# A change to a kernel

A Trainium2 kernel in raw Bass. Each change is traced through the code before it is run; then its result is given, and at the end why.

## The inputs

From the reference program:

~~~python
D_MODEL = 1024
BATCH = 1
SEQ = 256
DEPTH = 1
RNN_WIDTH = 1024
RNN_BLOCKS = 16
RNN_BLOCK_DIM = RNN_WIDTH // RNN_BLOCKS
CONV_WIDTH = 4
LRU_C = 8.0
N_HEADS = 8
HEAD_DIM = 128
ATTN_WIDTH = N_HEADS * HEAD_DIM
ROPE_DIM = HEAD_DIM // 4
ROPE_THETA = 500000.0
MOBA_BLOCK = 256
MOBA_TOPK = 3
Q_CHUNK = 256
N_EXPERTS = 32
TOP_K = 4
D_EXPERT = 1024
SWIGLU_LIMIT = 7.0
SWIGLU_ALPHA = 1.702
EXPERT_ROWS = 256
EPS = 1e-6
NEG = -1e30
kernel_name = 'hybrid_rglru_moba_moe'
_drawn_inputs = setup_inputs
def setup_inputs(seed: int = 0) -> dict:
    key = jax.random.key(seed)
    ks = jax.random.split(key, 21)
    f32 = jnp.float32
    def nrm(k, shape, scale):
        return jax.random.normal(k, shape, f32) * scale
    in_cols = 2 * RNN_WIDTH + 3 * ATTN_WIDTH + 2 * D_MODEL
    u = jax.random.uniform(ks[9], (DEPTH, RNN_WIDTH), f32, minval=0.9, maxval=0.999)
    s_lam = u ** (1.0 / LRU_C)
    return {
        'x': nrm(ks[0], (BATCH, SEQ, D_MODEL), 1.0),
        'norm_mix_g': 1.0 + nrm(ks[1], (DEPTH, D_MODEL), 0.02),
        'w_in': nrm(ks[2], (DEPTH, D_MODEL, in_cols), D_MODEL ** -0.5),
        'conv_w': nrm(ks[3], (DEPTH, CONV_WIDTH, RNN_WIDTH), CONV_WIDTH ** -0.5),
        'conv_b': nrm(ks[4], (DEPTH, RNN_WIDTH), 0.01),
        'lru_wx': nrm(ks[5], (DEPTH, RNN_BLOCKS, RNN_BLOCK_DIM, RNN_BLOCK_DIM), RNN_BLOCK_DIM ** -0.5),
        'lru_bx': nrm(ks[6], (DEPTH, RNN_WIDTH), 0.01),
        'lru_wa': nrm(ks[7], (DEPTH, RNN_BLOCKS, RNN_BLOCK_DIM, RNN_BLOCK_DIM), RNN_BLOCK_DIM ** -0.5),
        'lru_ba': nrm(ks[8], (DEPTH, RNN_WIDTH), 0.01),
        'lru_a_param': jnp.log(s_lam) - jnp.log1p(-s_lam),
        'w_proj_rnn': nrm(ks[10], (DEPTH, RNN_WIDTH, D_MODEL), RNN_WIDTH ** -0.5),
        'w_proj_attn': nrm(ks[11], (DEPTH, ATTN_WIDTH, D_MODEL), ATTN_WIDTH ** -0.5),
        'w_out': nrm(ks[12], (DEPTH, D_MODEL, D_MODEL), D_MODEL ** -0.5),
        'norm_ffn_g': 1.0 + nrm(ks[13], (DEPTH, D_MODEL), 0.02),
        'router_w': nrm(ks[14], (DEPTH, D_MODEL, N_EXPERTS), D_MODEL ** -0.5),
        'router_b': nrm(ks[15], (DEPTH, N_EXPERTS), 0.01),
        'expert_w_gu': nrm(ks[16], (DEPTH, N_EXPERTS, D_MODEL, 2 * D_EXPERT), D_MODEL ** -0.5),
        'expert_b_gu': nrm(ks[17], (DEPTH, N_EXPERTS, 2 * D_EXPERT), 0.01),
        'expert_w_down': nrm(ks[18], (DEPTH, N_EXPERTS, D_EXPERT, D_MODEL), D_EXPERT ** -0.5),
        'expert_b_down': nrm(ks[19], (DEPTH, N_EXPERTS, D_MODEL), 0.01),
        'norm_final_g': 1.0 + nrm(ks[20], (D_MODEL,), 0.02),
    }
def setup_inputs(seed=0):
    import zlib
    import numpy as np
    out = dict(_drawn_inputs(seed))
    spreads = {}
    factors = {'lru_bx': 21.683,
     'lru_ba': 34.255,
     'expert_b_gu': 8.0,
     'expert_b_down': 8.0,
     'norm_final_g': 8.727,
     'router_b': 2.706}
    for name, (base, spread) in spreads.items():
        noise = np.random.default_rng([zlib.crc32(name.encode()), seed]).standard_normal(out[name].shape)
        drawn = base * np.exp(spread * noise) if base else spread * noise
        out[name] = __import__('jax').numpy.asarray(drawn.astype(out[name].dtype))
    for name, factor in factors.items():
        out[name] = (out[name] * factor).astype(out[name].dtype)
    return out
~~~

## The kernel

This version passes the check below. Parts that the changes do not touch are left out, as marked.

~~~python
from contextlib import ExitStack
import numpy as np
import concourse.bass as bass
from concourse import mybir
D = 1024
T = 256
P = 128
KT = D // P
TT = T // P
H = 8
N_E = 32
TOP_K = 4
SLOTS = 64
# ... lines 14 to 16 left out
EPS = 1e-6
NEG = -1e30
ROPE = 32
# ... lines 20 to 28 left out
PIECES = 4
LOW, HIGH = -3.0e38, 3.0e38
V_GMIX, V_CONVW, V_CONVB, V_BX, V_BA, V_AP, V_GFFN, V_GROW, N_VEC = 0, 1, 5, 6, 7, 8, 9, 10, 11
GU_RUN = 4
DN_RUN = 4
def program(nc, x, vecs, rope, w_in, lru_wx, lru_wa, w_proj_rnn, w_proj_attn, w_out,
            router_w, router_b, w_gu, b_gu, w_down, b_down, norm_final_g, out):
    f32, f32r, bf16, i32 = mybir.dt.float32, mybir.dt.float32r, mybir.dt.bfloat16, mybir.dt.int32
    ALU, ACT, AX = mybir.AluOpType, mybir.ActivationFunctionType, mybir.AxisListType
# ... lines 38 to 40 left out
    with ctx:
        def sb(name, shape, dt=f32):
            return ctx.enter_context(nc.sbuf_tensor(name, shape, dt))
        def sem(name):
            return ctx.enter_context(nc.semaphore(name))
# ... lines 46 to 48 left out
        def at(name, kb, shape, dt=f32):
            return nc.alloc_sbuf_tensor_at(name, shape, dt, offset=slab0 + int(kb * KB))
        land = [at(f"land{i}", 16 * i, [P, KT, 512]) for i in range(LAND)]
        w_hi = at("w_hi", 32, [P, PIECES, KT, P], f32r)
        w_lo = at("w_lo", 48, [P, PIECES, KT, P], f32r)
        w_hi_rows = at("w_hi_rows", 32, [P, PIECES, 2, 512], f32r)
        w_lo_rows = at("w_lo_rows", 48, [P, PIECES, 2, 512], f32r)
# ... lines 56 to 71 left out
        mix_hi, mix_lo = at("mix_hi", 168, [P, KT, T], f32r), at("mix_lo", 176, [P, KT, T], f32r)
        x1T, hn = at("x1T", 184, [P, KT, T]), at("hn", 168, [P, TT, D])
# ... lines 74 to 76 left out
        sq_out = at("sq_out", 192, [P, TT, D], bf16)
        x_sb = at("x_sb", 160, [P, TT, D])
        gu = [[at(f"gu{par}_{m}", 96 * par + 32 * m, [P, GU_RUN, 2 * D]) for m in range(2)] for par in range(2)]
        dn = [at(f"dn{h}", 64 + 16 * h, [P, DN_RUN, D]) for h in range(2)]
        gfin = at("gfin", 160, [P, D])
        actT = at("actT", 164, [P, 4, P])
        y_sb = at("y_sb", 166, [P, 512])
        g1, l1, act_s = (at(n, 168 + 2 * i, [P, 512]) for i, n in enumerate(("g1", "l1", "act_s")))
        wT = [at(f"wT{i}", 174 + i, [P, T]) for i in range(2)]
# ... lines 86 to 92 stand in the diff
        squares = at("squares", 184, [P, TT, D], bf16)
        fin = at("fin", 188, [P, TT, D])
        part = [at(f"part{i}", 184 + 4 * i, [P, TT, D], bf16) for i in range(3)]
# ... lines 96 to 105 stand in the diff
        vec = sb("vec", [P, N_VEC, KT])
        rw = sb("rw", [P, KT, N_E])
        rbb = sb("rbb", [P, N_E])
        ident = sb("ident", [P, P])
        tri = sb("tri", [P, P], bf16)
        ones = sb("ones", [P, P], bf16)
        iota = sb("iota", [P, SLOTS])
        ident4 = sb("ident4", [P, N_E + 1])
        stat = sb("stat", [P, 72])
        ss, rstd = stat[:, 0:2], stat[:, 2:4]
        ss2, rstd2 = stat[:, 4:6], stat[:, 6:8]
        ss3, rstd3 = stat[:, 8:10], stat[:, 10:12]
        negm, gsum, rsum = stat[:, 12:14], stat[:, 14:16], stat[:, 16:18]
# ... lines 119 to 124 left out
        spu = stat[:, 48:56]
        sp2 = stat[:, 56:64]
        ss2p = stat[:, 64:68].rearrange("p (t n) -> p t n", t=TT)
        cnt_i = sb("cnt_i", [1, 1], i32)
        ps = ctx.enter_context(nc.psum_tensor("ps", [P, 8, 512], f32))
        hn_rows = hn[:, :, :].rearrange("q t (k p) -> q t k p", k=KT)
        x_rows = x_sb[:, :, :].rearrange("q t (p k) -> q t k p", k=KT)
        def by_rows(t):
            return t.rearrange("q (j p) -> q j p", j=DN_RUN)
# ... lines 134 to 140 stand in the diff
        gu_landed = [[sem(f"gu_landed{p}_{m}") for m in range(2)] for p in range(2)]
        early_landed = [[sem(f"early_landed{p}_{m}") for m in range(4)] for p in range(2)]
        dn_landed = [sem(f"dn_landed{h}") for h in range(2)]
        (vec_landed, rope_landed, wx_landed, wa_landed, b4_landed, rw_landed, rbb_landed,
         bdn_landed, gfin_landed, out_landed) = (sem(n + "_landed") for n in (
             "vec", "rope", "wx", "wa", "b4", "rw", "rbb", "bdn", "gfin", "out"))
        rot_landed = [sem("rotq_landed"), sem("rotk_landed")]
        consts_ready, bd_zeroed, pool_step = sem("consts_ready"), sem("bd_zeroed"), sem("pool_step")
        iota_ready, zrow_ready = sem("iota_ready"), sem("zrow_ready")
        bias_ready, dve_step = sem("bias_ready"), sem("dve_step")
        ss_ready, var_ready, sd_ready, xs_ready = (sem(n) for n in ("ss_ready", "var_ready", "sd_ready", "xs_ready"))
        xT_filled, xT_ready = sem("xT_filled"), sem("xT_ready")
        xT_hi = sem("xT_hi")
        ss1_ready, xs1_ready = sem("ss1_ready"), sem("xs1_ready")
        absap_ready, expap_ready, cc_ready = sem("absap_ready"), sem("expap_ready"), sem("cc_ready")
        xc_ready, rope_done = sem("xc_ready"), sem("rope_done")
        gates_filled, gates_read, tanh_done, a_ready = (sem(n) for n in (
            "gates_filled", "gates_read", "tanh_done", "a_ready"))
        zsig_ready, sxc_ready, a2_ready, m2_ready, mult_ready, gelu_ready, hg_ready, hghi_ready, hglo_ready = (
            sem(n) for n in ("zsig_ready", "sxc_ready", "a2_ready", "m2_ready", "mult_ready", "gelu_ready",
                             "hg_ready", "hghi_ready", "hglo_ready"))
        s_filled, negmax_ready, p_exp, p_ready = (sem(n) for n in (
            "s_filled", "negmax_ready", "p_exp", "p_ready"))
        pT_filled, pT_ready, o_filled, ohi_ready, o_ready = (sem(n) for n in (
            "pT_filled", "pT_ready", "o_filled", "ohi_ready", "o_ready"))
        mixr_done, mixsum_ready, mixT_filled, mixhi_ready, mix_ready = (sem(n) for n in (
            "mixr_done", "mixsum_ready", "mixT_filled", "mixhi_ready", "mix_ready"))
        first_half = sem("first_half")
        x1_ready, ss2_ready, var2_ready, sd2_ready, rstd2_ready, hn_ready = (sem(n) for n in (
            "x1_ready", "ss2_ready", "var2_ready", "sd2_ready", "rstd2_ready", "hn_ready"))
        x1T_filled, x1T_ready, x1T_last, rw_scaled, sel0_ready = (sem(n) for n in (
            "x1T_filled", "x1T_ready", "x1T_last", "rw_scaled", "sel0_ready"))
        part0_ready, rest_ready, part1_ready, parts_ready = (sem(n) for n in (
            "part0_ready", "rest_ready", "part1_ready", "parts_ready"))
        lg_filled, negm_ready, ex_ready, mask_ready, pos_filled, pos_ready = (sem(n) for n in (
            "lg_filled", "negm_ready", "ex_ready", "mask_ready", "pos_filled", "pos_ready"))
        gates_ready, count_ready, gT_filled, gT_ready, y_opened = (sem(n) for n in (
            "gates_ready", "count_ready", "gT_filled", "gT_ready", "y_opened"))
        sel_ready, gathered, xg_ready = sem("sel_ready"), sem("gathered"), sem("xg_ready")
        gu_used, dn_used, gu_read = sem("gu_used"), sem("dn_used"), sem("gu_read")
        wT_filled, wT_ready, glu_ready, sig_ready, t_ready, act_ready = (sem(n) for n in (
            "wT_filled", "wT_ready", "glu_ready", "sig_ready", "t_ready", "act_ready"))
        actT_filled, actT_ready, y_ready = sem("actT_filled"), sem("actT_ready"), sem("y_ready")
        added, held = sem("added"), sem("held")
        last_landed = [sem(f"last_landed{i}") for i in range(4)]
        moe_done, ss3_ready, sd3_ready, fin_ready = (sem(n) for n in (
# ... lines 187 to 189 left out
        def most_rows(eng):
            eng.wait_ge(count_ready, 1)
# ... lines 192 to 210 left out
        def _(sp):
            for t in range(TT):
                sp.dma_start(x_sb[:, t, :], x[0, t * P:(t + 1) * P, :]).then_inc(x_landed[t], 16)
# ... lines 214 to 324 left out
        def _(pool):
            steps = [0]
            def link(ins):
                steps[0] += 1
                ins.then_inc(pool_step, 1)
                pool.wait_ge(pool_step, steps[0])
# ... lines 331 to 346 left out
            for q in range(4):
                ins = pool.affine_select(out=ident4[:, :], in_=ident4[:, :], compare_op=ALU.not_equal, fill=1.0,
# ... lines 349 to 357 left out
        def _(pe):
            mm = nc.tensor.matmul
# ... lines 360 to 387 left out
            def by_rows_of(h, bank, src_hi, src_lo, mixing=False, between=None):
                for c in range(2):
                    q = 2 * h + c
                    p = q % PIECES
                    ks = (2 * p, 2 * p + 1)
# ... lines 393 to 396 left out
                    def times_hi(t, src):
                        rows = slice(t * P, (t + 1) * P)
# ... lines 399 to 401 left out
                    def times_lo(t):
                        rows = slice(t * P, (t + 1) * P)
# ... lines 404 to 416 left out
                    elif end:
                        for t in range(TT):
# ... lines 419 to 423 left out
                            if t == 0 and h >= 32:
                                last.then_inc(first_half, 1)
                    else:
# ... lines 427 to 429 left out
                        pe.wait_ge(lo_ready, q + 1)
# ... lines 431 to 434 left out
                last.then_inc(filled, 1)
            def lru_gates(j):
# ... lines 437 to 444 left out
                mm(ps[:, b, T:2 * T], wa_bd[:, j, :], xc[:, j, :], start=True, stop=True).then_inc(gates_filled, 1)
# ... lines 446 to 451 left out
            def scores(i):
# ... lines 453 to 459 left out
                mm(ps[:, 4 + i % 2, P:384], q[:, P:T], k, start=True, stop=True).then_inc(s_filled, 1)
# ... lines 461 to 468 left out
            def times_v(i):
# ... lines 470 to 478 left out
                mm(o[:, P:T], v1, pT[i % 2][:, T:384], start=False, stop=True).then_inc(o_filled, 1)
            for h in range(16, 20):
# ... lines 481 to 485 left out
                by_rows_of(h, h // 2 % 2 * 2, x_hi, x_lo)
            for i in range(H):
# ... lines 488 to 490 left out
                by_rows_of(h, h // 2 % 2 * 2, x_hi, x_lo)
# ... lines 492 to 497 left out
            for h in range(28, 32):
                if h % 2 == 0:
                    pe.wait_ge(evicted, h + 2)
                by_rows_of(h, h // 2 % 2 * 2, hg_hi, hg_lo)
                if h == 28:
                    times_v(H - 1)
            def turn_mix(b):
                pe.wait_ge(mixr_done, 4)
                pe.wait_ge(mixsum_ready, 2 * b + 2)
                for j in (2 * b, 2 * b + 1):
                    for c in range(2):
                        for t in range(TT):
                            last = nc.tensor.transpose(ps[:, j, c * T + t * P:c * T + (t + 1) * P],
                                                       z_ga[:, t, (2 * j + c) * P:(2 * j + c + 1) * P], ident[:, :])
                    last.then_inc(mixT_filled, 1)
            pe.wait_ge(o_ready, H)
            for h in range(32, 36):
                by_rows_of(h, 4 + h // 2 % 2 * 2, o_hi, o_lo)
# ... lines 516 to 559 stand in the diff
            mm(ps[:, 7, 64:96], ones[:, :], maskb[:, 0, :], start=True, stop=False)
            mm(ps[:, 7, 64:96], ones[:, :], maskb[:, 1, :], start=False, stop=True).then_inc(pos_filled, 1)
            keep_clock(3, 3)
            def gather(buf, bank=6):
                for k in range(KT):
                    for n, (t, q) in enumerate((t, q) for t in range(TT) for q in range(3)):
# ... lines 566 to 584 stand in the diff
                    last = nc.tensor.transpose(ps[:, 7, t * P:(t + 1) * P], gates4[:, t], ident[:, :])
                last.then_inc(gT_filled, 1)
                pe.wait_ge(gT_ready, 1)
                pe.wait_ge(bdn_landed, 64)
                for q in range(4):
                    t, rows = q // 2, slice(32 * q, 32 * q + 32)
                    mm(ps[:, q, :], gT4[rows, t * P:(t + 1) * P], bdn4[rows, :], start=False, stop=False)
            def combine(par, t, y=y_sb, stop=False):
                for h in range(2):
                    last = mm(ps[:, 2 * t + h, :], wT[par][64 * h:64 * h + 64, t * P:(t + 1) * P],
# ... lines 595 to 615 stand in the diff
                        for c in range(2):
                            for h in range(2):
                                last = mm(ps[64 * h:64 * h + 64, 4 + c, :], xg[:, k * SLOTS:(k + 1) * SLOTS],
# ... lines 619 to 624 stand in the diff
                for t in range(TT):
                    last = nc.tensor.transpose(ps[:, bank, t * P:(t + 1) * P], sel_g[par][:, t, :], ident[:, :])
                last.then_inc(wT_filled, 1)
            def turn_act(E, par):
                pe.wait_ge(act_ready, E + (par + 1))
                for j in range(4):
                    last = nc.tensor.transpose(ps[:, 7, j * P:(j + 1) * P], act_s[:, j * P:(j + 1) * P], ident[:, :])
                last.then_inc(actT_filled, 1)
            def down(half, bank=6, src=actT, js=range(DN_RUN), dn=dn):
                for j in js:
                    for h in range(2):
                        last = mm(ps[64 * h:64 * h + 64, bank, :], src[:, j, half * SLOTS:(half + 1) * SLOTS],
                                  dn[half][:, j, h * HALF:(h + 1) * HALF],
                                  start=half == 0 and j == 0, stop=half == 1 and j == DN_RUN - 1)
                return last
            def expert(E, X, par, meanwhile=None, first=False, at_once=False, early=0):
                up(E, X, par, first, early, at_once)
                turn_weights(X, par)
                pe.wait_ge(sel_ready, X + (par + 2))
                if not first:
# ... lines 645 to 649 left out
                elif at_once:
                    keep_clock(7, 5)
                if not (first or at_once):
                    combine(1 - par, 0)
                turn_act(E, par)
                if first or at_once:
# ... lines 656 to 659 left out
                pe.wait_ge(xg_ready, X + (par + 2))
                for half in range(2):
                    pe.wait_ge(dn_landed[half], 16 * E + 16 * (par + 1) - 16 * at_once)
                    down(half).then_inc(dn_used, 1)
# ... lines 664 to 667 left out
            def step(E, par, first=False):
# ... lines 669 to 673 left out
                if not first:
                    for half in range(2):
                        pe.wait_ge(dn_landed[half], 16 * (E + par))
                        down(half).then_inc(dn_used, 1)
                pe.wait_ge(gu_read, E + (par + 2))
                turn_weights(E, par, 5)
                pe.wait_ge(xg_ready, E + (par + 2))
# ... lines 681 to 684 left out
            def last_step():
# ... lines 686 to 691 left out
                pe.wait_ge(gu_read, e + 2)
# ... lines 693 to 740 left out
        def _(act):
# ... lines 742 to 785 left out
            for k in range(KT):
                if k % 2 == 0:
                    act.wait_ge(xT_filled, k // 2 + 1)
                A(x_hi[:, k, :], ps[:, 4 + k // 2, (k % 2) * T:(k % 2 + 1) * T], ACT.Copy,
                  scale=vec[:, V_GMIX, k:k + 1]).then_inc(xT_hi, 1)
# ... lines 791 to 799 left out
            def swap_rope(i, z):
                act.wait_ge(evicted, 4 + 12 + 4 * i)
                for half in range(2):
                    act.dma_start(rot[i][16 * half:16 * half + 16, :, :],
                                  z[16 * (1 - half):16 * (1 - half) + 16, :, :]).then_inc(rot_landed[i], 16)
# ... lines 805 to 813 left out
            for h in range(9, 11):
                turn(h)
                for j in range(4 * (h - 9), 4 * (h - 9) + 4):
                    A(th[:, j, :], sa[:, j, :], ACT.Tanh, scale=cpos[:, j:j + 1]).then_inc(tanh_done, 1)
            act.wait_ge(tanh_done, KT)
            for h in range(11, 13):
# ... lines 820 to 822 left out
                for j in range(4 * (h - 11), 4 * (h - 11) + 4):
                    A(sa[:, j, :], sa[:, j, :], ACT.Exp, scale=cneg[:, j:j + 1]).then_inc(a_ready, 1)
# ... lines 825 to 830 left out
            A(th[:, :, :], th[:, :, :], ACT.Sqrt).then_inc(mult_ready, 1)
# ... lines 832 to 846 left out
            def keep_pT(i):
# ... lines 848 to 850 left out
                A(pT[i % 2][:, :], ps[:, 6, 0:384], ACT.Copy).then_inc(pT_ready, 1)
            def keep_o(i):
                act.wait_ge(o_filled, i + 1)
                A(o_hi[:, i, :], ps[:, 7, 0:T], ACT.Copy).then_inc(ohi_ready, 1)
            exps(0)
            for i in range(1, H + 1):
# ... lines 857 to 862 left out
                if i == 1:
                    act.wait_ge(hg_ready, 1)
                    A(hg_hi[:, :, :], z_gate[:, :, :], ACT.Copy).then_inc(hghi_ready, 1)
# ... lines 866 to 870 left out
            def keep_mix(j):
                act.wait_ge(mixT_filled, j + 1)
                A(mix_hi[:, 2 * j:2 * j + 2, :], ps[:, j, :].rearrange("p (c t) -> p c t", c=2),
                  ACT.Copy).then_inc(mixhi_ready, 1)
# ... lines 875 to 883 left out
            def square(n, t, columns):
                A(sq_out[:, t, columns], x_sb[:, t, columns], ACT.Square,
                  accum_out=ss2p[:, t, n:n + 1]).then_inc(ss2_ready, 1)
            def keep_x1T(n):
                act.wait_ge(x1T_filled, n + 1)
                A(x1T[:, 2 * n:2 * n + 2, :], ps[:, n, :].rearrange("p (c t) -> p c t", c=2),
                  ACT.Copy).then_inc(x1T_ready, 1)
            A(spare, spare, ACT.Sqrt)
            for t in range(TT):
                act.wait_ge(x1_ready, t + 1)
# ... lines 894 to 910 stand in the diff
            for t in range(TT):
                act.wait_ge(rest_ready, t + 1)
                A(part[1][:, t, :], hn[:, t, :], ACT.Copy).then_inc(part1_ready, 1)
            A(spare, spare, ACT.Sigmoid)
            def expert(E, par, meanwhile=None):
                act.wait_ge(wT_filled, E + (par + 1))
                A(wT[par][:, :], ps[:, 7, 0:T], ACT.Copy).then_inc(wT_ready, 1)
                act.wait_ge(glu_ready, E + (par + 1))
                A(act_s[:, :], g1[:, :], ACT.Sigmoid, scale=ALPHA).then_inc(sig_ready, 1)
# ... lines 920 to 922 left out
                A(y_sb[:, :], ps[:, 6, :], ACT.Copy).then_inc(y_ready, 1)
            def keep_gates():
                act.wait_ge(gT_filled, 1)
                A(gT4[:, :], ps[:, 7, 0:T], ACT.Copy).then_inc(gT_ready, 1)
# ... lines 927 to 932 left out
            def step(E, par, first=False):
                act.wait_ge(glu_ready, E + (par + 1))
                A(act_s[:, :], g1[:, :], ACT.Sigmoid, scale=ALPHA).then_inc(sig_ready, 1)
                if not first:
                    act.wait_ge(dn_used, 2 * E + 2 * par)
                    A(y_sb[:, :], ps[:, 6, :], ACT.Copy).then_inc(y_ready, 1)
                act.wait_ge(wT_filled, E + (par + 1))
                A(wT[par][:, :], ps[:, 5, 0:T], ACT.Copy).then_inc(wT_ready, 1)
            step(STEPS, 0, first=True)
# ... lines 942 to 948 left out
            A(act_s[:, :], g1[:, :], ACT.Sigmoid, scale=ALPHA).then_inc(sig_ready, 1)
            act.wait_ge(wT_filled, E + 2)
            A(wT[1][:, :], ps[:, 5, 0:T], ACT.Copy).then_inc(wT_ready, 1)
            act.wait_ge(dn_used, 2 * (E + 1))
            A(y_sb[:, :], ps[:, 6, :], ACT.Copy).then_inc(y_ready, 1)
            act.wait_ge(dn_used, 2 * (E + 2))
            A(y_last[:, :], ps[:, 4, :], ACT.Copy).then_inc(y_ready, 1)
# ... lines 956 to 962 left out
            for t in range(TT):
# ... lines 964 to 967 left out
                A(rstd3[:, t:t + 1], ss3[:, t:t + 1], ACT.Sqrt, scale=1.0 / D, bias=eps).then_inc(sd3_ready, 1)
# ... lines 969 to 971 left out
        def _(dve):
            V = nc.vector
            steps = [0]
            def link(ins):
                steps[0] += 1
                ins.then_inc(dve_step, 1)
                dve.wait_ge(dve_step, steps[0])
            def rsqrt_mean(total, r, t, summed, var):
                dve.wait_ge(summed, t + 1)
                V.tensor_scalar(r[:, t:t + 1], total[:, t:t + 1], 1.0 / D, EPS, ALU.mult, ALU.add).then_inc(var, 1)
# ... lines 982 to 991 left out
            V.reciprocal(rstd, rstd).then_inc(var_ready, 1)
            dve.wait_ge(var_ready, 1)
            V.tensor_scalar(xs[:, 0, :], x_sb[:, 0, :], rstd[:, 0:1], None, ALU.mult).then_inc(xs_ready, 1)
# ... lines 995 to 998 left out
            def split_lo(q):
                dve.wait_ge(hi_ready, q + 1)
# ... lines 1001 to 1024 left out
            def conv(j):
# ... lines 1026 to 1032 left out
                for back in (1, 2, 3):
                    ins = V.scalar_tensor_tensor(out=xc[:, j, back:T], in0=z[:, 0:T - back],
# ... lines 1035 to 1056 left out
            def scan(js):
                for j in js:
                    ins = V.tensor_tensor_scan(out=xc[:, j, :], data0=sa[:, j, :], data1=sx[:, j, :], initial=0.0,
# ... lines 1060 to 1143 left out
            def bank(b):
                return ps[:, b, :].rearrange("p (c t) -> p c t", c=2)
            dve.wait_ge(zsig_ready, 1)
            for b in range(2):
                split_both(30 + 2 * b)
                split_both(31 + 2 * b)
                dve.wait_ge(filled, 28 + 2 * b + 2)
# ... lines 1151 to 1153 left out
            def add_attention(b):
                for t in range(TT):
                    if t == 0:
                        dve.wait_ge(first_half, b + 1)
                    else:
                        dve.wait_ge(filled, 32 + 2 * b + 2)
                    z = z_ga[:, t, 512 * b:512 * b + 512]
                    link(V.tensor_tensor(z, z, ps[:, 4 + 2 * b + t, :], ALU.mult))
                    V.tensor_tensor(z, z, z_gr[:, t, 512 * b:512 * b + 512], ALU.add).then_inc(mixsum_ready, 1)
            def leave_mix(j):
                dve.wait_ge(mixhi_ready, j + 1)
                V.tensor_tensor(mix_lo[:, 2 * j:2 * j + 2, :], bank(j), mix_hi[:, 2 * j:2 * j + 2, :].bitcast(f32),
                                ALU.subtract).then_inc(mix_ready, 1)
# ... lines 1167 to 1173 left out
            split_both(36)
            add_attention(1)
            split_lo(2 * 37)
            leave_mix(2)
            leave_mix(3)
            split_lo(2 * 37 + 1)
            split_both(38)
            dve.wait_ge(filled, 38)
            for t in range(TT):
# ... lines 1183 to 1225 stand in the diff
                                   scalar=1.0, in1=mask[:, :, :], op0=ALU.add, op1=ALU.mult).then_inc(pos_ready, 1)
# ... lines 1227 to 1247 stand in the diff
                                          iota[:, :].unsqueeze(1).to_broadcast([P, 2, SLOTS]),
                                          pos[:, t, ds(e, 1)], gates[:, t, ds(e, 1)], ALU.is_equal, ALU.mult)
                ins.then_inc(sel_ready, 1)
            def build(e, buf):
                V.tensor_copy(bsel[buf][:, :], ident4[:, ds(e, 1)].to_broadcast([P, SLOTS]))
                for t in range(TT):
                    V.tensor_scalar(sel[buf][:, t, :], iota[:, :], pos[:, t, ds(e, 1)], None, ALU.is_equal)
                weigh(buf, e)
            V.memset(stat[:, 30:31], 0.0).then_inc(gu_read, 1)
            def take_tokens(bank=6):
                V.tensor_tensor(xg[:, :].rearrange("p (k s) -> p k s", k=KT),
# ... lines 1259 to 1273 stand in the diff
            for t in range(TT):
                dve.wait_ge(part1_ready, t + 1)
                V.tensor_tensor(part[2][:, t, :], hn[:, t, :], part[1][:, t, :], ALU.subtract).then_inc(parts_ready, 1)
            dve.wait_ge(parts_ready, TT)
            def activation(E, par):
                dve.wait_ge(gu_used, 4 * E + 4 * (par + 1))
                V.tensor_scalar(by_rows(g1[:, :]), by_columns(ps[:, 4, :]), LIMIT, None, ALU.min).then_inc(glu_ready, 1)
                V.tensor_scalar(by_rows(l1[:, :]), by_columns(ps[:, 5, :]), LIMIT, -LIMIT, ALU.min, ALU.max).then_inc(gu_read, 1)
                dve.wait_ge(gu_read, E + (par + 2))
                V.scalar_tensor_tensor(out=l1[:, :], in0=l1[:, :], scalar=1.0, in1=g1[:, :], op0=ALU.add, op1=ALU.mult).then_inc(
# ... lines 1284 to 1290 left out
            def expert(E, X, e, par, bank=6):
                build(e + (par + 1), 1 - par)
                activation(E, par)
                dve.wait_ge(gathered, X + (par + 2))
                take_tokens(bank)
# ... lines 1296 to 1309 left out
            def again(p):
                dve.wait_ge(moe_done, TT)
                V.tensor_copy(y_hold[:, :, :], ps[:, 0:4, :]).then_inc(held, 1)
                V.tensor_scalar(pos[:, :, :], pos[:, :, :], -float(SLOTS), None, ALU.add).then_inc(pos_ready, 1)
                dve.wait_ge(pos_ready, p + 1)
                build(0, 0)
                dve.wait_ge(gathered, PER_PASS * p)
# ... lines 1317 to 1332 left out
def kernel(**inputs):
# ... lines 1334 to 1336 left out
    rows = [a["norm_mix_g"][0], *a["conv_w"][0], a["conv_b"][0], a["lru_bx"][0], a["lru_ba"][0], a["lru_a_param"][0],
            a["norm_ffn_g"][0], a["norm_ffn_g"][0].reshape(P, KT).T.reshape(D)]
    vecs = np.ascontiguousarray(np.stack(rows).reshape(N_VEC, KT, P).transpose(2, 0, 1).reshape(P, N_VEC * KT))
    half = ROPE // 2
# ... lines 1341 to 1359 left out
~~~

## The check

Each version is built for the chip and then run in the instruction-level simulator with its race detector on. The run must end, and the outputs must be finite and agree with the reference within bounds. A version can fail by a data race, a semaphore race, a deadlock, NaN or inf, wrong values, a read of memory that it has not written, or a refusal by the build. The simulator fills memory that was never written with NaN and refuses most reads of bytes that still belong to an earlier tile. The race detector takes semaphore waits and drains, with what follows from them, as order. Queue order serves between TensorE's matmuls and transposes, except in the row-tile case below; on another engine it does not order a compute instruction's write after an earlier compute instruction's read, whatever the distance. It also counts as data races, when nothing orders them, two engines on one PSUM bank and 32-partition quadrant, reads included; two matmuls from different row tiles of one tiling mode into one bank and quadrant; and two Pool instructions in which different Q7 cores both read or both write the same 16 partitions, the cores being counted from each operand's start partition. A wait on an engine's compute instruction covers its earlier compute instructions. Most reads of SBUF or PSUM bytes last written under another tensor's name are refused, padding included.

## Change 1, to the kernel above

~~~diff
--- before.py
+++ after.py
@@ -86,7 +86,7 @@
         xg = at("xg", 176, [P, 512])
         sel_g = [at(f"sel_g{i}", 178 + i, [P, TT, P]) for i in range(2)]
         sel = [at(f"sel{i}", 180 + i / 4, [P, TT, SLOTS], bf16) for i in range(2)]
-        bsel = [at(f"bsel{i}", 180.5 + i / 4, [P, SLOTS]) for i in range(2)]
+        bsel = [at(f"bsel{i}", 199.3125 + i / 4, [P, SLOTS]) for i in range(2)]
         dn_last = [at(f"dn_last{h}", 16 * h, [P, DN_RUN, D]) for h in range(2)]
         actT_last, y_last = at("actT_last", 176, [P, 4, P]), at("y_last", 170, [P, 512])
         y_hold = at("y_hold", 168, [P, 4, HALF])
@@ -96,10 +96,10 @@
         b4 = at("b4", 196, [P, HALF])
         bdn4, gT4 = at("bdn4", 200, [P, HALF]), at("gT4", 202, [P, T])
         sel0 = at("sel0", 203.25, [P, TT, SLOTS])
-        lg, rep = at("lg", 181, [P, TT, 36]), at("rep", 181.5, [P, TT, 36])
-        mask, ex = at("mask", 182, [P, TT, N_E]), at("ex", 182.25, [P, TT, N_E])
-        m8, v8 = at("m8", 182.5, [P, TT, 8]), at("v8", 182.5625, [P, TT, 8])
-        maskb = at("maskb", 182.625, [P, TT, N_E], bf16)
+        lg, rep = at("lg", 198, [P, TT, 36]), at("rep", 198.28125, [P, TT, 36])
+        mask, ex = at("mask", 198.5625, [P, TT, N_E]), at("ex", 198.8125, [P, TT, N_E])
+        m8, v8 = at("m8", 199.0625, [P, TT, 8]), at("v8", 199.125, [P, TT, 8])
+        maskb = at("maskb", 199.1875, [P, TT, N_E], bf16)
         gates4 = at("gates4", 182.75, [P, TT, 4, N_E])
         zrow = at("zrow", 203, [1, P], bf16)
         gates, pos = sb("gates", [P, TT, N_E + 1]), sb("pos", [P, TT, N_E + 1])
@@ -134,7 +134,7 @@
         def by_columns(t):
             return t.rearrange("q (p j) -> q j p", j=DN_RUN)
         x_landed = [sem(f"x_landed{t}") for t in range(TT)]
-        gathered_half, xg_half = sem("gathered_half"), sem("xg_half")
+        gathered_part, xg_part = sem("gathered_part"), sem("xg_part")
         first_landed, spare_ready = [sem(f"first_landed{i}") for i in range(2)], sem("spare_ready")
         w_landed = [sem(f"w_landed{i}") for i in range(LAND)]
         hi_ready, lo_ready, filled, evicted = sem("hi_ready"), sem("lo_ready"), sem("filled"), sem("evicted")
@@ -516,44 +516,76 @@
                 if h == 34:
                     turn_mix(0)
             def transpose_x1(n):
-                pe.wait_ge(x1_ready, n // 2 * 2 + 2)
+                pe.wait_ge(x1_ready, 2)
                 for c in range(2):
                     for t in range(TT):
                         last = nc.tensor.transpose(ps[:, n, c * T + t * P:c * T + (t + 1) * P],
                                                    x_sb[:, t, (2 * n + c) * P:(2 * n + c + 1) * P], ident[:, :])
                 last.then_inc(x1T_filled, 1)
-            def logits(n):
-                if n < 3:
-                    pe.wait_ge(x1T_ready, max(n + 1, TT))
-                else:
-                    pe.wait_ge(x1T_last, 1)
+            def transpose_rest(t):
+                pe.wait_ge(x1_ready, 2 + t + 1)
+                for c in range(4):
+                    last = nc.tensor.transpose(ps[:, 2 + t, c * P:(c + 1) * P],
+                                               x_sb[:, t, (4 + c) * P:(5 + c) * P], ident[:, :])
+                last.then_inc(x1T_filled, 1)
+            def logits(t, ks):
+                for k in ks:
+                    last = mm(ps[:, t, 0:N_E], x1T[:, k, t * P:(t + 1) * P], rw[:, k, :],
+                              start=k == 0, stop=k == KT - 1)
+                return last
+            def last_block():
                 for t in range(TT):
-                    for k in (2 * n, 2 * n + 1):
-                        last = mm(ps[:, t, 0:N_E], x1T[:, k, t * P:(t + 1) * P], rw[:, k, :],
-                                  start=n == 0 and k == 0, stop=n == 3 and k == KT - 1)
-                if n == 3:
-                    last.then_inc(lg_filled, 1)
-            def turn_first_x1():
-                transpose_x1(0)
-                transpose_x1(1)
+                    rows = slice(t * P, (t + 1) * P)
+                    for p in range(PIECES):
+                        q = 2 * 38 + p
+                        if t == 0:
+                            pe.wait_ge(hi_ready, q + 1)
+                        for k in (2 * p, 2 * p + 1):
+                            mm(ps[:, 6 + t, :], mix_hi[:, k, rows], w_hi_rows[:, p, k % 2, :], start=k == 0, stop=False)
+                            mm(ps[:, 6 + t, :], mix_lo[:, k, rows], w_hi_rows[:, p, k % 2, :], start=False, stop=False)
+                        if t == 0:
+                            pe.wait_ge(lo_ready, q + 1)
+                        for k in (2 * p, 2 * p + 1):
+                            last = mm(ps[:, 6 + t, :], mix_hi[:, k, rows], w_lo_rows[:, p, k % 2, :],
+                                      start=False, stop=k == KT - 1)
+                        if (t, p) == (0, 2):
+                            transpose_x1(0)
+                            transpose_x1(1)
+                        if (t, p) == (0, 3):
+                            last.then_inc(first_half, 1)
+                        if (t, p) == (1, 0):
+                            transpose_rest(0)
+                        if (t, p) == (1, 1):
+                            pe.wait_ge(rw_scaled, 1)
+                            pe.wait_ge(x1T_ready, 2)
+                            for half in range(TT):
+                                logits(half, range(4))
+                        if (t, p) == (1, 2):
+                            pe.wait_ge(x1T_ready, 3)
+                            logits(0, range(4, KT)).then_inc(lg_filled, 1)
+                last.then_inc(filled, 2)
             by_rows_of(36, 4, mix_hi, mix_lo, mixing=True, between=lambda: turn_mix(1))
             by_rows_of(37, 4, mix_hi, mix_lo, mixing=True)
-            by_rows_of(38, 6, mix_hi, mix_lo, between=turn_first_x1)
-            pe.wait_ge(rw_scaled, 1)
-            by_rows_of(39, 6, mix_hi, mix_lo, between=lambda: logits(0))
-            logits(1)
-            transpose_x1(2)
-            transpose_x1(3)
-            logits(2)
+            last_block()
+            transpose_rest(1)
             def open_y(t):
                 for h in range(2):
                     last = mm(ps[:, 2 * t + h, :], ident[:, :], x_sb[:, t, h * HALF:(h + 1) * HALF],
                               start=True, stop=False)
                 last.then_inc(y_opened, 1)
-            logits(3)
+            def add_bias(par):
+                for c in range(2):
+                    for h in range(2):
+                        rows = slice(32 * (2 * c + h), 32 * (2 * c + h) + 32)
+                        mm(ps[64 * h:64 * h + 64, 4 + c, :], bsel[par][rows, :], b4[rows, :], start=True, stop=False)
+            pe.wait_ge(bias_ready, 2)
+            pe.wait_ge(b4_landed, 64)
+            add_bias(0)
+            pe.wait_ge(x1T_last, 1)
+            logits(1, range(4, KT)).then_inc(lg_filled, 1)
             pe.wait_ge(zrow_ready, 1)
             keep_clock(3, 5)
-            pe.wait_ge(mask_ready, 1)
+            pe.wait_ge(mask_ready, TT)
             mm(ps[:, 7, 0:N_E], tri[:, :], maskb[:, 0, :], start=True, stop=True)
             mm(ps[:, 7, N_E:2 * N_E], ones[:, :], maskb[:, 0, :], start=True, stop=False)
             mm(ps[:, 7, N_E:2 * N_E], tri[:, :], maskb[:, 1, :], start=False, stop=True)
@@ -566,19 +598,19 @@
                         last = mm(ps[:, bank, k * SLOTS:(k + 1) * SLOTS], part[q][:, t, k * P:(k + 1) * P],
                                   sel[buf][:, t, :], start=n == 0, stop=n == 3 * TT - 1)
                 last.then_inc(gathered, 1)
+            def gather_first(q):
+                if q == 1:
+                    pe.wait_ge(count_ready, 1)
+                if q >= 2:
+                    pe.wait_ge(xg_part, q - 1)
+                for j in range(2):
+                    for t in range(TT):
+                        last = mm(ps[:, 6 + q % 2, j * SLOTS:(j + 1) * SLOTS], x_rows[:, t, 2 * q + j, :], sel0[:, t, :],
+                                  start=t == 0, stop=t == TT - 1)
+                last.then_inc(gathered if q == 3 else gathered_part, 1)
             pe.wait_ge(sel0_ready, 1)
-            pe.wait_ge(hn_ready, TT)
-            for half in range(2):
-                if half == 1:
-                    pe.wait_ge(count_ready, 1)
-                for j in range(4):
-                    k = 4 * half + j
-                    for t in range(TT):
-                        last = mm(ps[:, 6 + half, j * SLOTS:(j + 1) * SLOTS], hn[:, t, k * P:(k + 1) * P],
-                                  sel0[:, t, :], start=t == 0, stop=t == TT - 1)
-                last.then_inc((gathered_half, gathered)[half], 1)
-            pe.wait_ge(bias_ready, 2)
-            pe.wait_ge(b4_landed, 64)
+            gather_first(0)
+            gather_first(1)
             def add_b_down():
                 pe.wait_ge(gates_ready, 1)
                 for t in range(TT):
@@ -595,21 +627,18 @@
                               y[64 * h:64 * h + 64, :], start=False, stop=stop)
                 return last
             def up(E, X, par, first=False, early=0, over=False):
-                if first:
-                    pe.wait_ge(xg_half, 1)
-                else:
+                if not first:
                     pe.wait_ge(xg_ready, X + (par + 1))
-                pe.wait_ge(gu_read, E + (par + 1))
-                for c in range(2):
-                    for h in range(2):
-                        rows = slice(32 * (2 * c + h), 32 * (2 * c + h) + 32)
-                        mm(ps[64 * h:64 * h + 64, 4 + c, :], bsel[par][rows, :], b4[rows, :], start=True, stop=False)
+                    pe.wait_ge(gu_read, E + (par + 1))
+                    add_bias(par)
                 for m in range(4):
                     if early:
                         pe.wait_ge(early_landed[par][m], 16 * early)
                     elif m % 2 == 0:
                         pe.wait_ge(gu_landed[par][m // 2], 8 * E - 16 - 16 * (over and par))
-                    if first and m == 2:
+                    if first and m < 3:
+                        pe.wait_ge(xg_part, m + 1)
+                    elif first:
                         pe.wait_ge(xg_ready, 1)
                     for r in range(2):
                         k = 2 * m + r
@@ -619,6 +648,9 @@
                                           gu[par][m // 2][:, m % 2 * 2 + r, c * D + h * HALF:c * D + (h + 1) * HALF],
                                           start=False, stop=k == KT - 1)
                     last.then_inc(gu_used, 1)
+                    if first and m == 0:
+                        gather_first(2)
+                        gather_first(3)
             def turn_weights(X, par, bank=7):
                 pe.wait_ge(parts_ready, TT)
                 pe.wait_ge(sel_ready, X + (par + 1))
@@ -894,17 +926,23 @@
                 square(0, t, slice(0, 512))
             keep_x1T(0)
             keep_x1T(1)
-            for t in range(TT):
-                act.wait_ge(x1_ready, TT + t + 1)
-                square(1, t, slice(512, 1024))
-            keep_x1T(2)
+            act.wait_ge(x1_ready, 3)
+            square(1, 0, slice(512, 1024))
+            act.wait_ge(x1T_filled, 3)
+            A(x1T[:, 4:8, 0:P], ps[:, 2, :].rearrange("p (c t) -> p c t", c=4), ACT.Copy).then_inc(x1T_ready, 1)
             act.wait_ge(var2_ready, 1)
-            A(rstd2, rstd2, ACT.Sqrt).then_inc(sd2_ready, 1)
-            act.wait_ge(rstd2_ready, 1)
-            A(hn_rows[:, 1], x_rows[:, 1], ACT.Copy, scale=rstd2[:, 1:2]).then_inc(hn_ready, 1)
+            A(rstd2[:, 0:1], rstd2[:, 0:1], ACT.Sqrt).then_inc(sd2_ready, 1)
+            act.wait_ge(x1_ready, 4)
+            square(1, 1, slice(512, 1024))
+            act.wait_ge(var2_ready, 2)
+            A(rstd2[:, 1:2], rstd2[:, 1:2], ACT.Sqrt).then_inc(sd2_ready, 1)
+            act.wait_ge(filled, 40)
+            act.wait_ge(rstd2_ready, 2)
+            A(hn_rows[:, 0], x_rows[:, 0], ACT.Copy, scale=rstd2[:, 0:1]).then_inc(hn_ready, 1)
             act.wait_ge(negm_ready, 1)
             for t in range(TT):
                 A(ex[:, t, :], lg[:, t, 0:N_E], ACT.Exp, bias=negm[:, t:t + 1]).then_inc(ex_ready, 1)
+            A(hn_rows[:, 1], x_rows[:, 1], ACT.Copy, scale=rstd2[:, 1:2]).then_inc(hn_ready, 1)
             act.wait_ge(hn_ready, TT)
             for t in range(TT):
                 A(part[0][:, t, :], hn[:, t, :], ACT.Copy).then_inc(part0_ready, 1)
@@ -1183,43 +1221,43 @@
                 half = x_sb[:, t, 0:512]
                 V.tensor_tensor(half, half, ps[:, 4 + t, :], ALU.add).then_inc(x1_ready, 1)
             split_both(39)
-            for t in range(TT):
-                if t == 0:
-                    dve.wait_ge(first_half, 3)
-                else:
-                    dve.wait_ge(filled, 40)
+            def add_last(t):
                 half = x_sb[:, t, 512:1024]
                 V.tensor_tensor(half, half, ps[:, 6 + t, :], ALU.add).then_inc(x1_ready, 1)
-            dve.wait_ge(mix_ready, 4)
-            dve.wait_ge(filled, 40)
+            def mean_square(t, squares):
+                dve.wait_ge(ss2_ready, squares)
+                link(V.tensor_tensor(ss2[:, t:t + 1], ss2p[:, t, 0:1], ss2p[:, t, 1:2], ALU.add))
+                V.tensor_scalar(rstd2[:, t:t + 1], ss2[:, t:t + 1], 1.0 / D, EPS, ALU.mult, ALU.add).then_inc(var2_ready, 1)
+            def root(t):
+                dve.wait_ge(sd2_ready, t + 1)
+                V.reciprocal(rstd2[:, t:t + 1], rstd2[:, t:t + 1]).then_inc(rstd2_ready, 1)
+                dve.wait_ge(rstd2_ready, t + 1)
+            def choose(t):
+                dve.wait_ge(lg_filled, t + 1)
+                link(V.scalar_tensor_tensor(out=lg[:, t, 0:N_E], in0=ps[:, t, 0:N_E], scalar=rstd2[:, t:t + 1],
+                                            in1=rbb[:, :], op0=ALU.mult, op1=ALU.add))
+                link(V.max(m8[:, t, :], lg[:, t, 0:N_E]))
+                link(V.tensor_copy(v8[:, t, 0:TOP_K], m8[:, t, 0:TOP_K]))
+                link(V.match_replace(rep[:, t, :], v8[:, t, :], lg[:, t, :], HIGH))
+                V.tensor_scalar(maskb[:, t, :], rep[:, t, 0:N_E], HIGH, None, ALU.is_equal).then_inc(mask_ready, 1)
             V.memset(lg[:, :, N_E:36], LOW)
             V.memset(v8[:, :, TOP_K:8], LOW)
             dve.wait_ge(iota_ready, 1)
             V.tensor_copy(bsel[0][:, :], ident4[:, 0:1].to_broadcast([P, SLOTS])).then_inc(bias_ready, 1)
+            dve.wait_ge(first_half, 3)
+            add_last(0)
+            mean_square(0, 3)
+            root(0)
+            dve.wait_ge(rbb_landed, 16)
+            choose(0)
+            dve.wait_ge(filled, 40)
+            add_last(1)
             dve.wait_ge(x1T_filled, 4)
-            V.tensor_copy(x1T[:, 6:8, :], bank(3)).then_inc(x1T_last, 1)
-            dve.wait_ge(ss2_ready, 2 * TT)
-            link(V.reduce_sum(ss2, ss2p, AX.X))
-            V.tensor_scalar(rstd2, ss2, 1.0 / D, EPS, ALU.mult, ALU.add).then_inc(var2_ready, 1)
-            dve.wait_ge(sd2_ready, 1)
-            V.reciprocal(rstd2, rstd2).then_inc(rstd2_ready, 1)
-            dve.wait_ge(rstd2_ready, 1)
-            V.tensor_scalar(hn_rows[:, 0], x_rows[:, 0], rstd2[:, 0:1], None, ALU.mult).then_inc(hn_ready, 1)
-            dve.wait_ge(lg_filled, 1)
-            dve.wait_ge(rbb_landed, 16)
-            for t in range(TT):
-                ins = V.scalar_tensor_tensor(out=lg[:, t, 0:N_E], in0=ps[:, t, 0:N_E],
-                                             scalar=rstd2[:, t:t + 1], in1=rbb[:, :], op0=ALU.mult, op1=ALU.add)
-            link(ins)
-            for t in range(TT):
-                ins = V.max(m8[:, t, :], lg[:, t, 0:N_E])
-            link(ins)
+            V.tensor_copy(x1T[:, 4:8, P:T], ps[:, 3, :].rearrange("p (c t) -> p c t", c=4)).then_inc(x1T_last, 1)
+            mean_square(1, 4)
+            root(1)
+            choose(1)
             V.tensor_scalar(negm, m8[:, :, 0], -1.0, None, ALU.mult).then_inc(negm_ready, 1)
-            link(V.tensor_copy(v8[:, :, 0:TOP_K], m8[:, :, 0:TOP_K]))
-            for t in range(TT):
-                ins = V.match_replace(rep[:, t, :], v8[:, t, :], lg[:, t, :], HIGH)
-            link(ins)
-            V.tensor_scalar(maskb[:, :, :], rep[:, :, 0:N_E], HIGH, None, ALU.is_equal).then_inc(mask_ready, 1)
             link(V.tensor_scalar(mask[:, :, :], rep[:, :, 0:N_E], HIGH, None, ALU.is_equal))
             dve.wait_ge(pos_filled, 1)
             V.scalar_tensor_tensor(out=pos[:, :, 0:N_E], in0=ps[:, 7, 0:2 * N_E].rearrange("p (t e) -> p t e", t=TT),
@@ -1227,21 +1265,22 @@
             dve.wait_ge(pos_ready, 1)
             dve.wait_ge(iota_ready, 1)
             for t in range(TT):
-                ins = V.tensor_scalar(sel0[:, t, :], iota[:, :], pos[:, t, 0:1], None, ALU.is_equal)
+                ins = V.tensor_scalar(sel0[:, t, :], iota[:, :], pos[:, t, 0:1], rstd2[:, t:t + 1], ALU.is_equal, ALU.mult)
             ins.then_inc(sel0_ready, 1)
             link(V.reduce_max(cmax, ps[0:1, 7, 64:96], AX.X))
             V.tensor_copy(cnt_i[:, :], cmax).then_inc(count_ready, 1)
-            dve.wait_ge(ex_ready, TT)
-            link(V.tensor_tensor(ex[:, :, :], ex[:, :, :], mask[:, :, :], ALU.mult))
-            for t in range(TT):
-                ins = V.reduce_sum(gsum[:, t:t + 1], ex[:, t, :], AX.X)
-            link(ins)
-            link(V.reciprocal(rsum, gsum))
-            for t in range(TT):
-                V.tensor_scalar(gates[:, t, 0:N_E], ex[:, t, :], rsum[:, t:t + 1], None, ALU.mult)
-                ins = V.tensor_scalar(gates4[:, t], ex[:, t, :].unsqueeze(1).to_broadcast([P, 4, N_E]),
-                                      rsum[:, t:t + 1], None, ALU.mult)
-            ins.then_inc(gates_ready, 1)
+            def gate_weights():
+                dve.wait_ge(ex_ready, TT)
+                link(V.tensor_tensor(ex[:, :, :], ex[:, :, :], mask[:, :, :], ALU.mult))
+                for t in range(TT):
+                    ins = V.reduce_sum(gsum[:, t:t + 1], ex[:, t, :], AX.X)
+                link(ins)
+                link(V.reciprocal(rsum, gsum))
+                for t in range(TT):
+                    V.tensor_scalar(gates[:, t, 0:N_E], ex[:, t, :], rsum[:, t:t + 1], None, ALU.mult)
+                    ins = V.tensor_scalar(gates4[:, t], ex[:, t, :].unsqueeze(1).to_broadcast([P, 4, N_E]),
+                                          rsum[:, t:t + 1], None, ALU.mult)
+                ins.then_inc(gates_ready, 1)
             def weigh(buf, e):
                 for t in range(TT):
                     ins = V.tensor_scalar(sel_g[buf][:, t, :].rearrange("p (d s) -> p d s", d=2),
@@ -1259,15 +1298,22 @@
                                 ps[:, bank, :].rearrange("p (k s) -> p k s", k=KT),
                                 vec[:, V_GROW, :].unsqueeze(2).to_broadcast([P, KT, SLOTS]), ALU.mult).then_inc(
                     xg_ready, 1)
-            for half in range(2):
-                dve.wait_ge((gathered_half, gathered)[half], 1)
-                V.tensor_tensor(xg[:, half * 256:(half + 1) * 256].rearrange("p (k s) -> p k s", k=4),
-                                ps[:, 6 + half, 0:256].rearrange("p (k s) -> p k s", k=4),
-                                vec[:, V_GROW, 4 * half:4 * half + 4].unsqueeze(2).to_broadcast([P, 4, SLOTS]),
-                                ALU.mult).then_inc((xg_half, xg_ready)[half], 1)
-                if half == 0:
-                    dve.wait_ge(gates_ready, 1)
-                    weigh(0, 0)
+            def take_first(q):
+                if q < 3:
+                    dve.wait_ge(gathered_part, q + 1)
+                else:
+                    dve.wait_ge(gathered, 1)
+                V.tensor_tensor(xg[:, q * P:(q + 1) * P].rearrange("p (k s) -> p k s", k=2),
+                                ps[:, 6 + q % 2, 0:P].rearrange("p (k s) -> p k s", k=2),
+                                vec[:, V_GROW, 2 * q:2 * q + 2].unsqueeze(2).to_broadcast([P, 2, SLOTS]),
+                                ALU.mult).then_inc(xg_ready if q == 3 else xg_part, 1)
+            take_first(0)
+            take_first(1)
+            gate_weights()
+            dve.wait_ge(gates_ready, 1)
+            take_first(2)
+            take_first(3)
+            weigh(0, 0)
             for t in range(TT):
                 dve.wait_ge(part0_ready, t + 1)
                 V.tensor_tensor(hn[:, t, :], hn[:, t, :], part[0][:, t, :], ALU.subtract).then_inc(rest_ready, 1)
~~~

### Trace

1. Hunks in order.
 - Layout: `bsel` moves to 199.3125; `lg`, `rep`, `mask`, `ex`, `m8`, `v8`, `maskb` move from 181-182.75 to 198-199.3125.
 - Semaphores: `gathered_half`/`xg_half` become `gathered_part`/`xg_part`.
 - PE projection: blocks 38 and 39 become `last_block` (banks 6, 7), with transposes (banks 0-2) and logits (banks 0, 1) inside; `transpose_rest(1)` uses bank 3, `add_bias(0)` banks 4, 5; `mask_ready` now waits for TT.
 - PE gather: `gather_first(q)` reads `x_rows` instead of `hn`, alternating banks 6 and 7.
 - `up`: per-piece waits when first; gathers 2 and 3 after m=0.
 - ACT: per-t squares, roots and x1T copy; both `hn` rows.
 - DVE: per-t `add_last`, `mean_square`, `root`, `choose`; `sel0` times `rstd2`; `gate_weights` and `weigh` move; `take_first`.

2. Layout in KiB. `b4` ends at 198. lg is 288 bytes, to 198.28125; rep to 198.5625; mask to 198.8125; ex to 199.0625; m8 to 199.125; v8 to 199.1875; maskb (128 bytes) to 199.3125; the two `bsel` to 199.8125. `bdn4` begins at 200, and `part[2]` and `fin` end at 196, so no printed tensor overlaps. Earlier tenants of 198-200 may be in lines left out. The first new writes, the DVE memsets, follow `dve.wait_ge(filled, 38)`, so all of PE's mixing work precedes them.

3. Is anything read unwritten under its new name? `match_replace` reads 36 columns of `lg`: 0:32 come from the `scalar_tensor_tensor`, 32:36 from the memset. `v8` gets 4:8 by memset and 0:4 by copy. The `link` waits come after both memsets and cover them. `rep` is fully written per t before `mask` reads it, and `ex` is written by ACT after `negm_ready`.

4. `last_block` sums. For p=0..3, q is 76..79 and k is 2p, 2p+1. hi·hi at k=0 has start, and hi·lo at k=7 has stop. Each t runs all three products over 8 k. Waits at t=0 cover the weights for t=1. Banks 6 and 7 were last read by `add_attention(1)`; `turn_mix(1)` waited `mixsum_ready` 4, after those reads. `first_half` must reach 3: the two attention pairs give 1 and 2, and (0,3) gives the third if the mixing branch gives none. The previous code's wait of 3 for block 39 fits that. `filled` jumps 38 to 40 with the last matmul, so a wait for 39 is met later, never early.

5. Early transposes. At (0,2) `transpose_x1(0)` and `(1)` wait `x1_ready` 2. On DVE those adds follow `leave_mix(3)`, which waits `mixhi_ready`, so every reader of banks 0-3 is done. Could this hang? DVE makes the two adds before `split_both(39)`, and PE has already waited for `hi_ready` 79, so no cycle.

6. The chain through t=0. (0,3) raises `first_half`; DVE adds half 2 of t=0 from bank 6 while PE writes bank 7; `x1_ready` is 3. At (1,0) `transpose_rest(0)` fills bank 2, `x1T_filled` 3. ACT squares (`ss2_ready` 3), copies bank 2 into `x1T[:, 4:8, 0:P]` (`x1T_ready` 3), then waits `var2_ready` 1. DVE's `mean_square(0, 3)` needs only the three squares. ACT roots, DVE reciprocates, then `choose(0)` waits `lg_filled` 1, given at (1,2) after `x1T_ready` 3. PE needs nothing from `choose(0)` before that. The chain closes.

7. The chain through t=1. `filled` 40, `add_last(1)` from bank 7, `x1_ready` 4, bank 3 transposed, `x1T_filled` 4, DVE copy, `x1T_last`. ACT squares t=1 on `x1_ready` 4, giving `ss2_ready` 4; `var2_ready` 2 and `sd2_ready` 2 follow. PE runs `logits(1, range(4, KT))`, `lg_filled` 2. `rw_scaled` has an unseen producer, but the wait also preceded block 39 before.

8. Do PE writes and PSUM reads share a bank? Logits enter banks 0 and 1 after `x1T_ready` 2, past both ACT reads. `choose(0)` reads bank 0 while PE uses 7, 3, 4, 5, 1 and perhaps the clock bank. `keep_clock(3, 5)` follows `x1T_last`, past the DVE read of bank 3. Its body is left out; were its second number a bank, `keep_clock(7, 5)` after `up` would already disturb bank 5's live sums, so the first reads as the bank. The mask matmuls enter bank 7 after `x1_ready` 4, past `add_last(1)`.

9. `add_bias(0)` early. Banks 4 and 5 were last read by the first-half adds, covered by `x1_ready` 2. The gu_read wait dropped for the first expert only guarded those banks. `bsel[0]` is covered by `bias_ready` 2 if its other increment is early; that line and b4's DMA issue are left out. The row tiles write separate bank halves: h=0 partitions 0-63, h=1 64-127. The Trainium skill's PSUM page clears bits per bank and quadrant, so the two starts in one bank do not interfere, and bits stay set until `up` adds with start=False.

10. Moved writes over old tenants. `hn` at 168-176 lies over `mix_hi`; ACT waits `filled` 40. `part[0]` and `part[1]` at 184-192 lie over `x1T`; ACT waited `negm_ready`, which follows `choose(1)` and therefore `lg_filled` 2, the last x1T reader. `part[2]` lies over `sq_out`; DVE waited `ss2_ready` 4. `xg`, `sel_g` and `gates4` lie over `mix_lo`, written after DVE's `filled` 40.

11. `sel0` and the first gather. The two pointer scalars, `pos` and `rstd2`, are both fp32 and so share a dtype, as the Trainium skill's VectorE page requires of a pair. x times (sel·rstd) equals the former hn times sel. `x_rows[:, t, k, :]` steps 8 elements along the partition and matches hn's k-th block, since `hn_rows[:, 1]` is copied from `x_rows[:, 1]` in that order. Partition dim is untouched, so the operand is legal in its partitions.

12. The four-piece handshake. Gather 0 to bank 6, gather 1 to bank 7 after `count_ready` (past `reduce_max` on bank 7). q=0,1,2 raise `gathered_part` to 1,2,3; q=3 raises `gathered` to 1. Gather 2 waits `xg_part` 1, gather 3 waits 2: each bank's read is finished. `up` m=0,1,2 wait `xg_part` 1,2,3, m=3 `xg_ready` 1. take_first(q) writes xg columns 128q on, exactly k=2q, 2q+1. Between, `gate_weights` waits only `ex_ready`, which ACT produces without PE. No cycle.

13. Does a later tenant overwrite `x_sb` while gathers 2 and 3 read it? `actT` and `y_sb` need `gu_used` and later products, after those gathers in PE order. `gfin` at 160 is loaded by unseen lines. `open_y`, the former late PE reader, is not called in any printed stretch before `up`, so a load gated on `y_opened` comes after the gathers. If gated only on `hn_ready` it could race; that line is left out.

14. Remaining order. `weigh(0, 0)` comes after `gates_ready` and still gives the first `sel_ready`; `turn_weights` follows `up` on PE, and DVE reaches `weigh` once PE has issued gather 3. The removed PE wait on `hn_ready` went with the reads of `hn`; later gathers use `part`, behind `parts_ready`. `mask_ready` TT matches two increments.

15. Weighing. No printed line leaves an access unordered or a count unmet. The riskiest new access is PE reading `x_sb` late in `gather_first(2)` and `(3)`; for `actT` and `y_sb` it is closed by `gu_used`, and for `gfin` it depends on unseen gating. The residents of 198-200 are the second risk, limited by `filled` 38. The forecast is that the version passes.

Verdict before the run: it passes the check (chance of passing: 82 in 100).

### Result

The version passed the check.

## Why change 1 passed

A near version failed with a data race:

~~~text
RaceCondition: Single-core race (core 0)
WRITE(lg_125) without proper synchronization with prior op READ(mix_lo_80) which is PE instruction #1460, but this WRITE is only synchronized with PE instructions through #1444.
Prior Instruction I-2223 :  PE Matmult out=[dt.float32@ps_set+3072:[[4096, 128], [1, 512]]] in=[dt.float32r@w_hi_rows_53_set+2560:[[4096, 128], [1, 512]], dt.float32r@mix_lo_80_set+1280:[[2048, 128], [1, 128]]] start_tensor_calc=False stop_tensor_calc=False tile_size=(128, 128) tile_position=(0, 0) 
Current Instruction I-5342 : DVE Memset out=[dt.float32@lg_125_set+32:[[72, 128], [36, 2], [1, 4]]] mode=Const constant=4284592614 
~~~

From that version to this one (the hunks that bear on the fault; 2 others are left out):

~~~diff
--- before.py
+++ after.py
@@ -87,5 +87,5 @@
         sel_g = [at(f"sel_g{i}", 178 + i, [P, TT, P]) for i in range(2)]
         sel = [at(f"sel{i}", 180 + i / 4, [P, TT, SLOTS], bf16) for i in range(2)]
-        bsel = [at(f"bsel{i}", 180.5 + i / 4, [P, SLOTS]) for i in range(2)]
+        bsel = [at(f"bsel{i}", 199.3125 + i / 4, [P, SLOTS]) for i in range(2)]
         dn_last = [at(f"dn_last{h}", 16 * h, [P, DN_RUN, D]) for h in range(2)]
         actT_last, y_last = at("actT_last", 176, [P, 4, P]), at("y_last", 170, [P, 512])
@@ -97,8 +97,8 @@
         bdn4, gT4 = at("bdn4", 200, [P, HALF]), at("gT4", 202, [P, T])
         sel0 = at("sel0", 203.25, [P, TT, SLOTS])
-        lg, rep = at("lg", 181, [P, TT, 36]), at("rep", 181.5, [P, TT, 36])
-        mask, ex = at("mask", 182, [P, TT, N_E]), at("ex", 182.25, [P, TT, N_E])
-        m8, v8 = at("m8", 182.5, [P, TT, 8]), at("v8", 182.5625, [P, TT, 8])
-        maskb = at("maskb", 182.625, [P, TT, N_E], bf16)
+        lg, rep = at("lg", 198, [P, TT, 36]), at("rep", 198.28125, [P, TT, 36])
+        mask, ex = at("mask", 198.5625, [P, TT, N_E]), at("ex", 198.8125, [P, TT, N_E])
+        m8, v8 = at("m8", 199.0625, [P, TT, 8]), at("v8", 199.125, [P, TT, 8])
+        maskb = at("maskb", 199.1875, [P, TT, N_E], bf16)
         gates4 = at("gates4", 182.75, [P, TT, 4, N_E])
         zrow = at("zrow", 203, [1, P], bf16)
@@ -938,9 +937,11 @@
             act.wait_ge(var2_ready, 2)
             A(rstd2[:, 1:2], rstd2[:, 1:2], ACT.Sqrt).then_inc(sd2_ready, 1)
+            act.wait_ge(filled, 40)
             act.wait_ge(rstd2_ready, 2)
-            A(hn_rows[:, 1], x_rows[:, 1], ACT.Copy, scale=rstd2[:, 1:2]).then_inc(hn_ready, 1)
+            A(hn_rows[:, 0], x_rows[:, 0], ACT.Copy, scale=rstd2[:, 0:1]).then_inc(hn_ready, 1)
             act.wait_ge(negm_ready, 1)
             for t in range(TT):
                 A(ex[:, t, :], lg[:, t, 0:N_E], ACT.Exp, bias=negm[:, t:t + 1]).then_inc(ex_ready, 1)
+            A(hn_rows[:, 1], x_rows[:, 1], ACT.Copy, scale=rstd2[:, 1:2]).then_inc(hn_ready, 1)
             act.wait_ge(hn_ready, TT)
             for t in range(TT):
@@ -1248,5 +1249,4 @@
             mean_square(0, 3)
             root(0)
-            V.tensor_scalar(hn_rows[:, 0], x_rows[:, 0], rstd2[:, 0:1], None, ALU.mult).then_inc(hn_ready, 1)
             dve.wait_ge(rbb_landed, 16)
             choose(0)
~~~

The weakest place is DVE's early scratch writing. `V.memset(lg[:, :, N_E:36], LOW)` now follows only `dve.wait_ge(filled, 38)` and `split_both(39)`, while PE's `last_block` still reads `mix_hi` and `mix_lo`; `filled` reaches 40 only at its end. In the kernel before the change the same memset stood after `dve.wait_ge(filled, 40)`.

`mix_lo` fills 176 to 184 KiB. In the near version `lg` began at 181, which is float 1280 of `mix_lo`, the start of k=5. The message's PE read, `mix_lo_80_set+1280` into `ps_set+3072` (bank 6), is t=0, k=5, p=2; `lg_125_set+32` lies inside its 128 floats. DVE was ordered behind PE only through #1444. The line that keeps it right is `at("lg", 198, ...)`: the scratch now stands at 198 to 199.8125, clear of both operands.

Other writes were exposed likewise (not run separately), among them the `v8` memset at 182.5625 over `mix_lo`'s k=6, `bsel[0]` at 180.5 over its k=4, and DVE's `hn_rows[:, 0]` over `mix_hi`, ordered after PE only as far as `transpose_rest(0)` (`x1T_filled` 3, by way of ACT's `sd2_ready`) while PE went on with the rest of t=1. `v8` and `bsel` moved with the scratch, and the `hn` row went to ACT behind `act.wait_ge(filled, 40)`.

The rule, from the check's description and the message: a write must be ordered after an earlier read of the same bytes by another engine.

On a chip. No chip run of this version is shown, and a pass in the simulator leaves that open.

The trace in hindsight. Right forecast, but the deciding risk was only half seen. Step 2 laid out the new addresses correctly and so closed the overlap, yet never asked why the scratch left 181.

Step 2 is false at "so all of PE's mixing work precedes them": `filled` 38 leaves `last_block`, with 48 matmuls on `mix_hi` and `mix_lo`, still to finish. Step 15 repeats it as "limited by `filled` 38".

Step 10 did close the `hn` overlap with `filled` 40.

Steps 2 (earlier tenants), 4 (mixing branch), 7 (`rw_scaled`), 8 (`keep_clock`), 9 (`bias_ready`, `b4`) and 13 (`gfin`) rested on left-out lines. The pass settles these for the checker only.

To carry over. When scratch writes move ahead of the wait that ended a matmul block, compare each scratch tensor's byte range with the operands that block still reads; either a wait behind the last read of those bytes or a disjoint address must cover it.
